# A change to a kernel

A Trainium2 kernel in raw Bass. Each change is traced through the code before it is run; then its result is given, and at the end why.

## The inputs

From the reference program:

~~~python
D_MODEL = 2048
BATCH = 1
SEQ = 128
DEPTH = 1
DEC_BATCH = 1
DEC_SEQ = 256
PAST_LEN = 128
GRID_W = 64
D_MIX = D_MODEL
GLA_WIDTH = D_MIX // 2
GLA_HEADS = 4
GLA_DV = GLA_WIDTH // GLA_HEADS
GLA_DK = GLA_DV // 2
GLA_KDIM = GLA_HEADS * GLA_DK
GLA_RANK = 16
GLA_TAU = 16.0
GLA_CHUNK = 64
HY_WIDTH = D_MIX - GLA_WIDTH
HY_ORDER = 2
HY_SHORT = 3
HY_BANDS = 16
HY_PE_DIM = 1 + 2 * HY_BANDS
HY_FILTER_HIDDEN = 64
HY_TARGET = 1e-2
HY_FAST_PCT = 0.3
HY_SLOW_PCT = 1.5
N_GROUPS = 4
EXP_PER_GROUP = 4
N_EXPERTS = N_GROUPS * EXP_PER_GROUP
TOP_K_IN_GROUP = 2
D_EXPERT = D_MODEL // 4
N_IN_COLS = 2 * GLA_KDIM + 2 * GLA_WIDTH + 2 * GLA_RANK + (HY_ORDER + 1) * HY_WIDTH
EPS = 1e-6
kernel_name = 'hybrid_gla_hyena_hmoe_diffusion_step'
~~~

The reference program's inputs, by name, type and shape:

~~~text
x_prompt: float32 [1, 128, 2048]
x_sample: float32 [1, 256, 2048]
c: float32 [1, 2048]
state_gla_fwd: float32 [1, 1, 4, 128, 256]
state_gla_bwd: float32 [1, 1, 4, 128, 256]
c_ctx: float32 [2048]
w_ada: float32 [1, 2048, 12288]
b_ada: float32 [1, 12288]
g_pre_mix: float32 [1, 2048]
g_post_mix: float32 [1, 2048]
g_pre_ffn: float32 [1, 2048]
g_post_ffn: float32 [1, 2048]
w_in: float32 [1, 2048, 6176]
w_dec_f: float32 [1, 16, 512]
b_dec_f: float32 [1, 512]
w_dec_b: float32 [1, 16, 512]
b_dec_b: float32 [1, 512]
g_gla: float32 [1, 256]
hy_conv_w: float32 [1, 3, 3072]
hy_conv_b: float32 [1, 3072]
hy_w1: float32 [1, 33, 64]
hy_b1: float32 [1, 64]
hy_w2: float32 [1, 64, 64]
hy_b2: float32 [1, 64]
hy_w3: float32 [1, 64, 4096]
hy_freq: float32 [1, 64]
hy_bias: float32 [1, 2, 1024]
g_hy: float32 [1, 1024]
w_out: float32 [1, 2048, 2048]
w_router_grp: float32 [1, 2048, 4]
b_router_grp: float32 [1, 4]
w_router_exp: float32 [1, 2048, 16]
b_router_exp: float32 [1, 16]
w_exp_gate: float32 [1, 16, 2048, 512]
w_exp_up: float32 [1, 16, 2048, 512]
w_exp_down: float32 [1, 16, 512, 2048]
~~~

## The kernel

This version passes the check below. Parts that the changes do not touch are left out, as marked.

~~~python
import math
from contextlib import ExitStack
import numpy as np
import concourse.bass as bass
from concourse import mybir
F32 = mybir.dt.float32
I32 = mybir.dt.int32
ALU = mybir.AluOpType
ACT = mybir.ActivationFunctionType
AX = mybir.AxisListType
P = 128
D = 2048
KT = D // P
SEQ, DEC = 128, 256
NT = (SEQ + DEC) // P
TOK = NT * P
COND = [0, 1, 1]
# ... lines 18 to 22 left out
HALF = HYW // 2
# ... lines 24 to 26 left out
NE = NG * EPG
DE = 512
EPS = 1e-6
NCOL = 512
COL_Q, COL_K, COL_V, COL_G = 0, 512, 1024, 2048
COL_LR, COL_HY = 3072, 3104
SLOT = 4096
RING = 3
BLK = 64
# ... lines 36 to 89 left out
class Engine:
    def __init__(self, eng, step_sem):
        self.e, self.step, self.n, self.last = eng, step_sem, {}, None
    def op(self, ins, sem=None):
        sem = self.step if sem is None else sem
        ins.then_inc(sem, 1)
        self.n[sem.name] = self.n.get(sem.name, 0) + 1
        self.last = (sem, self.n[sem.name])
    def sync(self):
        self.e.wait_ge(*self.last)
ARENA = 26112
MIX = 6144
AT_ARENA = RING * SLOT
AT_HT = AT_ARENA + ARENA
AT_MOD = AT_HT + KT * TOK
AT_GAIN = AT_MOD + 6 * NCOL
MEM = AT_GAIN + 4 * NCOL
MOE_SLOTS = [0, SLOT, 2 * SLOT, 20480, 30720, 12288, 16384, 34816, 38912]
LOADS_A_EXPERT = 6
def build(nc, T):
    ctx = ExitStack()
    with ctx:
        def sb(name, shape, dt=F32):
            return ctx.enter_context(nc.sbuf_tensor("s_" + name, shape, dt))
        sems = {}
        def S(name):
            if name not in sems:
                sems[name] = ctx.enter_context(nc.semaphore(name))
            return sems[name]
        mem = sb("mem", [P, MEM])
        ring_mem = mem[:, 0:AT_ARENA]
        arena = mem[:, AT_ARENA:AT_HT]
        hT = mem[:, AT_HT:AT_MOD].rearrange("p (k t) -> p k t", k=KT)
        mod = mem[:, AT_MOD:AT_GAIN].rearrange("p (q n) -> p q n", q=6)
        gain = mem[:, AT_GAIN:MEM].rearrange("p (q n) -> p q n", q=4)
        base = sb("base", [P, 4 * P + 32])
        masks = sb("masks", [P, 2, P], I32)
        ones = sb("ones", [P, P])
        reset = sb("reset", [P, TOK])
        attm = sb("attm", [P, 2, 2, P])
        sT = sb("sT", [P, KT, 32])
        modT = sb("modT", [P, 2, 2, KT])
        colA = sb("colA", [P, 50])
        colB = sb("colB", [P, 96])
# ... lines 134 to 139 stand in the diff
        tab_i = sb("tab_i", [P, MAXB + 2 + NE], I32)
        idx_i = sb("idx_i", [BLK, 1], I32)
        ident, tri = base[:, 0:P], base[:, P:2 * P]
        sel = base[:, 2 * P:4 * P].rearrange("p (c m) -> p c m", c=2)
        total = base[:, 4 * P:4 * P + 32]
        ps = ctx.enter_context(nc.psum_tensor("ps", [P, 8, NCOL], F32))
        def region(start, *shape, rows=P):
            n = int(np.prod(shape))
            assert start + n <= ARENA, (start, n)
            v = arena[0:rows, start:start + n]
# ... lines 150 to 152 left out
            sizes = dict(zip(names, shape))
            return v.rearrange(f"p ({' '.join(names)}) -> p {' '.join(names)}", **sizes)
        x_sb = region(2 * MIX, NT, D)
        y_sb = region(3 * MIX, NT, D)
        h_tm = region(0, NT, D)
        w1s = region(24576, HID, rows=PE_DIM)
        w2s = region(24640, HID, rows=HID)
        pe_sb = region(24704, TOK, rows=PE_DIM)
        ftmp = region(25088, 2, TOK, rows=HID)
# ... lines 162 to 221 left out
        y_dram = nc.dram_tensor("y_slots", [NE * BLK + 3 * DEC, D], F32).ap()
        gate_dram = nc.dram_tensor("gate_rows", [2, D], F32).ap()
        tok_dram = nc.dram_tensor("tok_of_slot", [(MAXB + 1) * BLK, 1], I32).ap()
        x_rows = [T["x_prompt"][0], T["x_sample"][0, 0:P], T["x_sample"][0, P:2 * P]]
        out_rows = [T["y_prompt"][0], T["y_sample"][0, 0:P], T["y_sample"][0, P:2 * P]]
        uses, used = {}, {b: [] for b in range(8)}
        def nth_read(reader, key):
            names = used[uses[key][0]]
            return sum(reader in uses[k][1] for k in names[:uses[key][2]])
        def wait_read(eng, reader, key):
            eng.wait_ge(S(f"free_{reader}{uses[key][0]}"), nth_read(reader, key))
        def take(pe, bank, key, readers=("dve",)):
            assert key not in uses, key
            if used[bank]:
                for r in uses[used[bank][-1]][1]:
                    wait_read(pe, r, used[bank][-1])
            uses[key] = (bank, readers, len(used[bank]) + 1)
            used[bank].append(key)
        def filled(key):
            return S(f"full{uses[key][0]}")
        def read(eng, key):
            bank, _, nth = uses[key]
            eng.wait_ge(S(f"full{bank}"), nth)
            return bank
# ... lines 246 to 258 stand in the diff
                ins.then_inc(S("ring_used"), 1)
                released.append((S("ring_used"), n))
            else:
                ins.then_inc(filled(key), 1)
                released.append((filled(key), uses[key][2]))
        def w_block(w, row0, col0):
            return w[row0:row0 + 8 * P, col0:col0 + NCOL].rearrange("(k p) n -> p k n", p=P)
        w_ada, w_in, w_out = T["w_ada"][0], T["w_in"][0], T["w_out"][0]
        SCAN = [[(0, None, 0), (1, 0, 1), (2, 2, 3), (3, 3, 4), (4, 4, 5)],
                [(1, None, 0), (0, 0, 1), (5, 2, 3), (4, 3, 4), (3, 4, 5)]]
# ... lines 269 to 276 stand in the diff
        def _(pe):
            mm, tr = nc.tensor.matmul, nc.tensor.transpose
            pe.wait_ge(S("in_base"), 16)
            pe.wait_ge(S("in_rowsA"), 16 * 6)
            take(pe, 5, "colA")
            tr(ps[:, 5, 0:50], rowsA, ident[0:50, 0:50]).then_inc(filled("colA"), 1)
            pe.wait_ge(S("in_rowsB"), 32)
            take(pe, 4, "colB")
            tr(ps[:, 4, 0:96], rowsB, ident[0:96, 0:96]).then_inc(filled("colB"), 1)
# ... lines 286 to 291 stand in the diff
                ada_at[0] += 1
                w = next_slot(pe, w_ada[k * P:(k + 1) * P, third * SLOT:(third + 1) * SLOT])
                for n in range(8):
                    bank, j = ADA_BANK + n // 4, n % 4
                    key = ADA_KEYS[third * 2 + n // 4]
                    if k == 0 and j == 0:
                        take(pe, bank, key)
                    m = mm(ps[32 * j:32 * j + 32, bank, :], sT[:, k, :], w[:, n, :], start=(k == 0),
                           stop=(k == KT - 1), skip_group_check=True)
                    if k == KT - 1 and n == 3:
                        m.then_inc(filled(key), 1)
                slot_done(m, key if k == KT - 1 else None)
            def x_turn(kt):
                take(pe, kt % 2, f"xT{kt}", ("act",))
                for t in range(NT):
                    m = tr(ps[:, kt % 2, t * P:(t + 1) * P], h_tm[:, t, kt * P:(kt + 1) * P], ident)
                m.then_inc(filled(f"xT{kt}"), 1)
            pe.wait_ge(S("sT_ready"), 2)
            for k in range(KT):
                ada_step()
                if k == KT - 8:
                    pe.wait_ge(S("hid_ready"), 1)
                    take(pe, 3, "hid2")
                    mm(ps[0:HID, 3, 0:TOK], w2s, ftmp[:, 1, :], start=True, stop=True).then_inc(filled("hid2"), 1)
                    pe.wait_ge(S("x_scaled"), NT)
                if KT - 8 <= k < KT - 1:
                    for kt in range(3 * (k - KT + 8), min(KT, 3 * (k - KT + 8) + 3)):
                        x_turn(kt)
            def mod_columns(q, bank):
                take(pe, bank, f"modT{q}")
                for m_ in range(4):
                    m = tr(ps[:, bank, m_ * P:(m_ + 1) * P], mod[:, q, m_ * P:(m_ + 1) * P], ident)
                m.then_inc(filled(f"modT{q}"), 1)
            wait_read(pe, "dve", ADA_KEYS[0])
# ... lines 326 to 333 stand in the diff
                    for m_ in range(n):
                        bk = f"{key}_{m_}"
                        if kh == 0:
                            take(pe, banks[m_], bk, readers)
                        for k in range(8):
                            kk = kh * 8 + k
                            if key == "q" and m_ == 0:
                                pe.wait_ge(S("h_modulated"), kk + 1)
                            if kind == "fm":
                                m = mm(ps[:, banks[m_], 0:TOK], v[:, k, m_ * P:(m_ + 1) * P], hT[:, kk, :],
                                       start=(kk == 0), stop=(kk == KT - 1))
                            else:
                                m = mm(ps[:, banks[m_], :], hT[:, kk, m_ * P:(m_ + 1) * P], v[:, k, :],
                                       start=(kk == 0), stop=(kk == KT - 1))
# ... lines 348 to 358 stand in the diff
                j = k % 4
                m = mm(ps[32 * j:32 * j + 32, 4, 0:TOK], wlr[:, k, :], hT[:, k, :], start=(k < 4), stop=(k >= KT - 4),
                       skip_group_check=True)
            m.then_inc(filled("lr"), 1)
            wait_read(pe, "act", "lr")
            pe.wait_ge(S("in_dec"), 128)
            for d in range(2):
                for h in range(HEADS):
# ... lines 367 to 375 stand in the diff
                    take(pe, 4 + t % 2, f"ks{d}{t}", ("act",))
# ... lines 377 to 384 stand in the diff
                for i in range(5):
                    for d in range(2):
                        c = SCAN[d][i][0]
                        r = CHUNK * (c % 2)
                        take(pe, 4 - d, f"upd{h}{i}{d}")
                        m = mm(ps[:, 4 - d, 0:DV], ksT[d][r:r + CHUNK, c // 2, h * DK:(h + 1) * DK],
                               vtm[r:r + CHUNK, c // 2, h * DV:(h + 1) * DV], start=True, stop=True)
                        m.then_inc(filled(f"upd{h}{i}{d}"), 1)
            def gla_scores(h, t):
                take(pe, 5, f"att{h}{t}")
                for d in range(2):
                    m = mm(ps[:, 5, d * P:(d + 1) * P], Bb[d][:, h, t * P:(t + 1) * P],
                           Pb[d][:, h, t * P:(t + 1) * P], start=True, stop=True)
                m.then_inc(filled(f"att{h}{t}"), 1)
            def gla_output(h, t):
                take(pe, t, f"o{h}{t}", ("act", "dve"))
# ... lines 401 to 404 left out
                for d in range(2):
                    mm(ps[:, t, 0:DV], attm[:, t % 2, d, :], vtm[:, t, h * DV:(h + 1) * DV], start=(d == 0),
                       stop=False, skip_group_check=True)
                inter = [(d, c) for d in range(2) for c in (2 * t, 2 * t + 1) if c in STATE_IN[d]]
                for d, c in inter:
                    r = CHUNK * (c % 2)
                    m = mm(ps[r:r + CHUNK, t, 0:DV], Pb[d][:, h, c * CHUNK:(c + 1) * CHUNK],
                           Sst[:, d, STATE_IN[d][c], :], start=False, stop=(d, c) == inter[-1],
                           skip_group_check=True)
                m.then_inc(filled(f"o{h}{t}"), 1)
# ... lines 415 to 421 left out
            def hy_turn(hb, part):
                wait_read(pe, "dve", f"hy{hb}{part}_3")
                for t in range(NT):
# ... lines 425 to 428 left out
                    m.then_inc(filled(key), 1)
            def transform(src, rows, tiles, key, bank, readers):
# ... lines 431 to 434 left out
                m.then_inc(filled(key), 1)
            def filter_taps(ho):
# ... lines 437 to 439 left out
                for t in range(NT):
                    for d in range(2):
                        take(pe, 4 + d, f"f{ho}{t}{d}")
                        mm(ps[:, 4 + d, :], hdn[:, t * P:(t + 1) * P], w3[:, d, :], start=True,
                           stop=True).then_inc(filled(f"f{ho}{t}{d}"), 1)
            def filter_norms(ho):
                pe.wait_ge(S("absf_ready"), NT * (ho + 1))
                for s, q in enumerate(SEQS):
                    take(pe, 4 + s, f"norm{ho}{s}")
                    for t in q["tiles"]:
                        m = mm(ps[:, 4 + s, :], ones[:, :], fs[:, t, :], start=(t == q["tiles"][0]),
                               stop=(t == q["tiles"][-1]))
                    m.then_inc(filled(f"norm{ho}{s}"), 1)
            def filter_spectrum(ho):
# ... lines 454 to 456 left out
                nth = 0
                for q in SEQS:
                    for r in q["re"]:
                        transform(lambda t: fs[:, t, :], r, q["tiles"], f"G{ho}{r}", 4 + nth % 2, ("act",))
                        nth += 1
                    for r in q["im"]:
                        transform(lambda t: ff[:, t, 0, :], r, q["tiles"], f"G{ho}{r}", 4 + nth % 2, ("act",))
                        nth += 1
            def long_conv(ho):
# ... lines 466 to 468 left out
                nth = 0
                for q in SEQS:
                    for re, im in zip(q["re"], q["im"]):
                        for r in (re, im):
# ... lines 473 to 480 stand in the diff
                    for t in q["tiles"]:
                        take(pe, t, f"c{ho}{t}")
                        for r in rows:
# ... lines 484 to 494 stand in the diff
                else:
                    filter_spectrum(ho)
# ... lines 497 to 503 stand in the diff
                    take(pe, kt % 4, f"yT{g}{kt}", ("act",))
                    for t in range(NT):
                        src = gtm[:, t, kt * P:(kt + 1) * P] if g == 0 else \
                            z2[:, t, kt // 4, (kt % 4) * P:(kt % 4 + 1) * P]
                        m = tr(ps[:, kt % 4, t * P:(t + 1) * P], src, ident)
                    m.then_inc(filled(f"yT{g}{kt}"), 1)
# ... lines 510 to 520 stand in the diff
                    key, bank = f"h2T{t}{g}", (0, 1, 2, 4)[g]
                    take(pe, bank, key, ("act" if g % 2 == 0 else "dve",))
                    for i in range(4):
                        kt = 4 * g + i
                        m = tr(ps[:, bank, i * P:(i + 1) * P], h_tm[:, t, kt * P:(kt + 1) * P], ident)
                    m.then_inc(filled(key), 1)
# ... lines 527 to 529 left out
            take(pe, 5, "routerT", ("act",))
            for k in range(KT):
                j = k % 4
                m = mm(ps[32 * j:32 * j + 32, 5, 0:TOK], wr[:, k, :], hT[:, k, :], start=(k < 4), stop=(k >= KT - 4),
                       skip_group_check=True)
            m.then_inc(filled("routerT"), 1)
            def turn_back(t):
                for g in range(4):
                    key, bank = f"h2{t}{g}", (0, 1, 2, 4)[g]
                    take(pe, bank, key, ("act",))
                    for i in range(4):
                        m = tr(ps[:, bank, i * P:(i + 1) * P], hT[:, 4 * g + i, t * P:(t + 1) * P], ident)
                    m.then_inc(filled(key), 1)
# ... lines 543 to 545 left out
            for t in range(NT):
                m = mm(ps[:, 6, t * 32:t * 32 + 32], rT[:, t * P:(t + 1) * P], total, start=True, stop=True,
                       skip_group_check=True)
            m.then_inc(filled("router"), 1)
# ... lines 550 to 560 left out
            m.then_inc(filled("rank"), 1)
# ... lines 562 to 570 left out
            for j in range(LOADS_A_EXPERT):
                pe.sem_inc(S(f"used{j}"), 1)
            pe.sem_inc(S("x_turns"), 1)
# ... lines 574 to 578 left out
            def expert_block(e, b):
                pe.wait_ge(S("he_ready"), b + 1)
                pe.wait_ge(S("x_turned"), b * 2 + 2)
                for kh in range(2):
                    for which in range(2):
                        weights_in(e, 2 * kh + which)
                    for k in range(8):
                        for which in range(2):
# ... lines 587 to 589 left out
                            if k == 7:
                                m.then_inc(S(f"used{2 * kh + which}"), 1)
# ... lines 592 to 602 left out
                for kh in range(2):
# ... lines 604 to 610 left out
                    m.then_inc(S(f"used{4 + kh}"), 1)
# ... lines 612 to 620 left out
            for c in range(2):
                for j in range(4):
                    key = f"gate1{j}{c}"
                    take(pe, 4 * c + j, key)
                    mm(ps[:, 4 * c + j, :], sel[32 * j:32 * j + 2, c, :], mod[32 * j:32 * j + 2, 5, :],
                       start=True, stop=True).then_inc(filled(key), 1)
        @block.sync
        def _(sp):
            sp.dma_start(rowsA[0:16, :], T["c_ctx"].rearrange("(k p) -> k p", p=P)).then_inc(S("in_rowsA"), 16)
            sp.dma_start(rowsA[16:32, :], T["c"][0].rearrange("(k p) -> k p", p=P)).then_inc(S("in_rowsA"), 16)
            sp.dma_start(rowsA[32:40, :], T["g_hy"][0].rearrange("(k p) -> k p", p=P)).then_inc(S("in_rowsA"), 16)
            sp.dma_start(rowsA[40:42, :], T["g_gla"][0].rearrange("(k p) -> k p", p=P)).then_inc(S("in_rowsA"), 16)
# ... lines 633 to 645 stand in the diff
                    w = (wu, wg)[j % 2][e].rearrange("(p k) n -> p k n", k=KT)[:, 8 * (j // 2):8 * (j // 2) + 8, :]
                else:
                    w = wd[e].rearrange("(p k) n -> p k n", k=4)[:, 2 * (j - 4):2 * (j - 4) + 2, :]
# ... lines 649 to 655 stand in the diff
            sp.wait_ge(S("x2_ready"), NT)
            load_weights(0, 4)
            for t in range(NT):
                wait_read(sp, "act", f"h2{t}3")
                sp.dma_start(h_dram[t * P:(t + 1) * P, :], h_tm[:, t, :]).then_inc(S("h_stored"), 16)
            sp.wait_ge(filled("router"), uses["router"][2])
            load_weights(1, 1)
            load_weights(1, 2)
            sp.wait_ge(S("h_stored"), 16 * NT)
            load_weights(0, 5)
            load_weights(1, 0)
            sp.wait_ge(S("tables_ready"), 1)
            for e in range(NE):
                done = sp.value_load(tab_i[0:1, MAXB + 2 + e:MAXB + 3 + e], min_val=1, max_val=MAXB)
                for j in range(LOADS_A_EXPERT):
                    later = LOADS_A_EXPERT * e + j + len(MOE_SLOTS)
                    if later < LOADS_A_EXPERT * NE:
                        sp.wait_ge(S(f"used{j}"), done + 1)
                        sp.nop(nofuse=True)
                        load_weights(*divmod(later, LOADS_A_EXPERT))
            for t in range(NT):
                sp.wait_ge(S("out_ready"), t + 1)
                sp.dma_start(out_rows[t], yga[t][0]).then_inc(S("out_done"), 16)
            sp.wait_ge(S("out_done"), 16 * NT)
        @block.gpsimd
        def _(pool):
            g = Engine(pool, S("pool_step"))
            g.op(nc.gpsimd.memset(sT[:, :, :], 0.0), S("sT_zero"))
            g.op(nc.gpsimd.memset(mod[:, :, :], 0.0), S("rows_zero"))
# ... lines 685 to 690 stand in the diff
            g.op(nc.gpsimd.iota(tok_i[:, :], [[P, NT]], base=0, channel_multiplier=1))
            g.sync()
            g.op(nc.gpsimd.memset(reset[:, :].rearrange("p (c s) -> p c s", s=CHUNK)[:, :, 0:1], 0.0), S("pool_const"))
            pool.wait_ge(S("rows_zero"), 2)
            bias = T["b_ada"][0].rearrange("(q j n) -> j q n", j=4, n=NCOL)
            for c in range(2):
                pool.dma_start(mod[c:P:32, :, :], bias).then_inc(S("in_rows"), 16)
            for i, name in enumerate(("g_pre_mix", "g_post_mix", "g_pre_ffn", "g_post_ffn")):
# ... lines 699 to 701 left out
            pool.dma_start(wlr, w_in[:, COL_LR:COL_LR + 2 * RANK].rearrange("(k p) n -> p k n", p=P)
# ... lines 703 to 710 left out
            for h in range(HEADS):
# ... lines 712 to 719 left out
                for d, name in enumerate(("new_fwd", "new_bwd")):
                    pool.dma_start(T[name][0, 0, h], Sst[:, d, 1, :]).then_inc(S("state_out"), 16)
            for i in range(3):
                rows = slice((NE * BLK) + i * DEC, (NE * BLK) + (i + 1) * DEC)
                pool.dma_start(y_dram[rows, :], T["x_sample"][0]).then_inc(S("y_filled"), 16)
# ... lines 725 to 728 left out
            for hb in range(2):
                for o in range(2):
                    ho = 2 * hb + o
                    cols = slice(hb * HALF, (hb + 1) * HALF)
                    if ho > 0:
                        pool.wait_ge(S("fsd_ready"), NT * ho)
                    if o == 0:
                        pool.dma_start(decay, T["k_decay"][:, :, cols]).then_inc(S("in_decay"), 16)
                    pool.dma_start(w3, w3v[:, :, o, cols]).then_inc(S("in_w3"), 16)
                    pool.dma_start(biasr[0:1, :], T["hy_bias"][0, o:o + 1, cols]).then_inc(S("in_bias"), 16)
            pool.wait_ge(S("mod_ready"), 2)
            for c in range(2):
# ... lines 741 to 746 stand in the diff
            wrg, wre = T["w_router_grp"][0], T["w_router_exp"][0]
            pool.dma_start(wr[:, :, 0:NG], wrg.rearrange("(k p) n -> p k n", p=P)).then_inc(S("in_router"), 16)
# ... lines 749 to 761 stand in the diff
                    pool.indirect_dma_start(
                        out=tok_dram, out_offset=bass.IndirectOffsetOnAxis(ap=slot_i[:, r, t:t + 1], axis=0),
                        in_=tok_i[:, t:t + 1], in_offset=None).then_inc(S("tok_set"), 16)
# ... lines 765 to 785 left out
        def _(act):
            a = Engine(act, S("act_step"))
            A = nc.scalar.activation
            def load(dst, src, sem):
                act.dma_start(dst, src).then_inc(S(sem), 16)
# ... lines 791 to 866 left out
            for hb, part, ho in HYENA_BLOCKS:
# ... lines 868 to 872 left out
                for m_ in range(4):
                    key, c = f"hy{hb}{part}_{m_}", part * 8 + hb * 4 + m_
                    b = read(act, key)
                    a.op(A(hyT[:, m_, :], ps[:, b, 0:TOK], ACT.Identity, bias=colB[:, 72 + c:73 + c],
                           scale=colB[:, 24 + c:25 + c]), freed("act", key))
# ... lines 878 to 948 left out
            act.sem_inc(S("y_read_act"), 1)
            act.sem_inc(S("y_stored"), 1)
            turned(2)
            with act.Fori(0, nblk) as b:
# ... lines 953 to 961 left out
                rows = y_dram[bass.ds(b * BLK, BLK), :].rearrange("r (a c n) -> r a c n", a=2, c=2)
                for c in range(2):
                    act.dma_start(rows[:, :, c, :], ysl[c * BLK:(c + 1) * BLK, :, :]).then_inc(S("y_stored"), 16)
# ... lines 965 to 970 left out
        def _(dve):
# ... lines 972 to 984 left out
            def sine_argument(key, bcol):
# ... lines 986 to 990 left out
                v.op(ve.tensor_scalar(n, u, 1 / (2 * math.pi), MAGIC, ALU.mult, ALU.add))
# ... lines 992 to 994 left out
                v.op(ve.scalar_tensor_tensor(out=u, in0=n, scalar=-TWO_PI_HI, in1=u, op0=ALU.mult, op1=ALU.add))
                v.sync()
                v.op(ve.scalar_tensor_tensor(out=u, in0=n, scalar=-TWO_PI_LO, in1=u, op0=ALU.mult, op1=ALU.add))
# ... lines 998 to 1001 left out
            def mod_row(q):
                b = read(dve, ADA_KEYS[q])
                dve.wait_ge(S("in_rows"), 16 * 10)
                v.op(ve.tensor_tensor(mod[:, q, :], mod[:, q, :], ps[:, b, :], ALU.add), freed("dve", ADA_KEYS[q]))
                if q % 3 == 0:
                    return
                v.sync()
                g = gain[:, {1: 0, 2: 1, 4: 2, 5: 3}[q], :]
                if q % 3 == 1:
                    v.op(ve.scalar_tensor_tensor(out=mod[:, q, :], in0=mod[:, q, :], scalar=1.0, in1=g, op0=ALU.add,
# ... lines 1012 to 1017 stand in the diff
            sine_argument("hid2", 1)
            mod_row(0)
            mod_row(1)
            def mod_columns(q, i):
                b = read(dve, f"modT{q}")
                v.op(ve.tensor_copy(modT[:, i, :, :].rearrange("p c (j m) -> p c j m", j=4),
                                    ps[:, b, :].rearrange("p (m j r) -> p r j m", m=4, j=4)[:, 0:2, :, :]),
                     freed("dve", f"modT{q}"))
            mod_columns(0, 0)
            mod_columns(1, 1)
            v.sync()
            wait_read(dve, "act", f"xT{KT - 1}")
            for kt in range(KT):
                for c, toks in ((0, slice(0, SEQ)), (1, slice(SEQ, TOK))):
# ... lines 1032 to 1037 stand in the diff
                    wait_read(dve, "act", f"la{d}{h}")
                    v.op(ve.tensor_scalar(Pb[d][:, h, :], ps[:, b, 0:TOK], colA[:, 42 + 4 * d + h:43 + 4 * d + h], 0.0,
                                          ALU.add, ALU.min), freed("dve", f"la{d}{h}"))
# ... lines 1041 to 1043 left out
            for d in range(2):
# ... lines 1045 to 1047 left out
                for h in range(HEADS):
                    s = slice(None, None, (1, -1)[d])
                    v.op(ve.tensor_tensor_scan(Bb[d][:, h, s], reset[:, :], Pb[d][:, h, s], 0.0, ALU.mult, ALU.add))
# ... lines 1051 to 1056 stand in the diff
                dve.wait_ge(S("decay_exp"), 3 * (d + 1))
                v.op(ve.tensor_copy(decs[:, d, :, :].rearrange("p h c -> p (h c)"), chunks(Pb[d])[:, :, LAST[d]]))
                v.sync()
                v.op(ve.scalar_tensor_tensor(out=Pb[d], in0=qf, scalar=DK ** -0.5, in1=Pb[d], op0=ALU.mult,
# ... lines 1061 to 1067 stand in the diff
                    if i == 1 and h > 0:
                        dve.wait_ge(S("state_out"), 32 * h)
                    if i == 2:
                        dve.wait_ge(S("in_s0"), 32 * (h + 1))
                    for d in range(2):
# ... lines 1073 to 1075 left out
                        if old is None:
                            v.op(ve.tensor_copy(Sst[:, d, new, :], upd), sem)
                        else:
                            v.op(ve.scalar_tensor_tensor(out=Sst[:, d, new, :], in0=Sst[:, d, old, :],
                                                         scalar=decs[:, d, h, c:c + 1], in1=upd, op0=ALU.mult,
                                                         op1=ALU.add), sem)
# ... lines 1082 to 1148 left out
            def long_conv(ho):
                wait_read(dve, "act", f"G{ho}5")
                for q in SEQS:
                    for re, im in zip(q["re"], q["im"]):
# ... lines 1153 to 1159 left out
                        v.op(ve.tensor_tensor(Yb[:, im, :], Yb[:, im, :], tB, ALU.add), S("Y_ready"))
# ... lines 1161 to 1165 left out
                    b = read(dve, f"c{ho}{t}")
                    dst = zx[:, 0, t, :] if ho % 2 == 0 else z2[:, t, ho // 2, :]
                    v.op(ve.tensor_tensor(dst, ps[:, b, :], zx[:, 1 + ho % 2, t, :], ALU.mult), freed("dve", f"c{ho}{t}"))
# ... lines 1169 to 1174 stand in the diff
                    gla_head(2 * part + 1)
                    if part == 1:
                        inverse_roots(8, NT * HEADS)
                        for t in range(NT):
                            for h in range(HEADS):
                                o, c = gtm[:, t, h * DV:(h + 1) * DV], 8 + t * HEADS + h
# ... lines 1181 to 1195 stand in the diff
                    for i in range(4):
                        kt = 4 * g + i
                        v.op(ve.tensor_scalar(hT[:, kt, t * P:(t + 1) * P], ps[:, b, i * P:(i + 1) * P],
                                              modT[:, 1, COND[t], kt:kt + 1], modT[:, 0, COND[t], kt:kt + 1],
                                              ALU.mult, ALU.add), freed("dve", f"h2T{t}{g}") if i == 3 else None)
            def norm_tile(t):
                wait_read(dve, "act", f"wo3_{t}")
                v.op(ve.tensor_reduce(stat[:, 24 + t:25 + t], stat[:, 36 + 4 * t:40 + 4 * t], AX.X, ALU.add),
                     S("squares_summed"))
                inverse_roots(24 + t, 1)
                if t == 0:
                    dve.wait_ge(S("in_x_again"), 16 * NT)
                v.op(ve.scalar_tensor_tensor(out=x_sb[:, t, :], in0=y_sb[:, t, :], scalar=stat[:, 24 + t:25 + t],
                                             in1=x_sb[:, t, :], op0=ALU.mult, op1=ALU.add), S("x2_ready"))
                if t == 2:
                    h_columns2(0)
# ... lines 1212 to 1219 stand in the diff
                    v.op(ve.tensor_tensor(y_sb[:, t, js], y_sb[:, t, js], ps[:, b, :], ALU.mult), freed("dve", f"wo{nb}_{t}"))
                    if nb == 3:
                        v.sync()
# ... lines 1223 to 1233 left out
            step(ve.tensor_tensor(r_log, lg, br.unsqueeze(1).to_broadcast([P, NT, NG + NE]), ALU.add), freed("dve", "router"))
# ... lines 1235 to 1298 left out
            for name in ("he_ready", "he_turned", "y_read_dve"):
                dve.sem_inc(S(name), 1)
# ... lines 1301 to 1340 left out
def kernel(**inputs):
# ... lines 1342 to 1346 left out
    T = {name: nc.dram_tensor("in_" + name, a.shape, mybir.dt.from_np(a.dtype), kind="ExternalInput").ap()
         for name, a in arrays.items()}
    for name, shape in _OUTS:
        T[name] = nc.dram_tensor("out_" + name, shape, F32, kind="ExternalOutput").ap()
# ... lines 1351 to 1353 left out
~~~

## The check

Each version is built for the chip and then run in the instruction-level simulator with its race detector on. The run must end, and the outputs must be finite and agree with the reference within bounds. A version can fail by a data race, a semaphore race, a deadlock, NaN or inf, wrong values, a read of memory that it has not written, or a refusal by the build. The simulator fills memory that was never written with NaN and refuses most reads of bytes that still belong to an earlier tile.

## Change 1, to the kernel above

~~~diff
--- before.py
+++ after.py
@@ -134,6 +134,7 @@
         hdn = sb("hdn", [HID, TOK])
         stat = sb("stat", [P, 64])
         decs = sb("decs", [P, 2, HEADS, NCH])
+        one_col = sb("one_col", [P, 2, 32])
         slot_i = sb("slot_i", [P, 2, NT], I32)
         wpair = sb("wpair", [P, 2, NT])
         tok_i = sb("tok_i", [P, NT], I32)
@@ -246,13 +247,15 @@
         def freed(reader, key):
             return S(f"free_{reader}{uses[key][0]}")
         loads, released = [], []
-        def slot_view(i):
-            return ring_mem[:, SLOT * (i % RING):SLOT * (i % RING + 1)]
+        def slot_view(slot):
+            return ring_mem[:, SLOT * slot:SLOT * (slot + 1)]
         def next_slot(pe, src):
             i = len(loads)
-            loads.append(src)
-            pe.wait_ge(S(f"ring{i % RING}"), 16 * (i // RING + 1))
-            return slot_view(i).rearrange("p (k n) -> p k n", k=8)
+            slot = i % RING if i < KT else (i - KT + 1) % 2
+            nth = 1 + sum(n == slot for n, _ in loads)
+            loads.append((slot, src))
+            pe.wait_ge(S(f"ring{slot}"), 16 * nth)
+            return slot_view(slot).rearrange("p (k n) -> p k n", k=8)
         def slot_done(ins, key=None):
             if key is None:
                 n = 1 + sum(s is S("ring_used") for s, _ in released)
@@ -269,8 +272,36 @@
         STATE_IN = [{1: 0, 2: 2, 3: 3, 4: 4, 5: 5}, {0: 0, 5: 2, 4: 3, 3: 4, 2: 5}]
         ADA_BANK = 6
         ADA_KEYS = ["ada0", "ada1", "ada2", "ada3", "ada4", "ada5"]
+        CHUNKS, PIECES = 16, 4
+        ADA_SUMS = {("q", 1): 0, ("k", 1): 1, ("v1", 0): 2, ("v1", 1): 3, ("g0", 0): 4, ("g0", 1): 5, ("g1", 0): 6,
+                    ("g1", 1): 7, ("hy00", 0): 8, ("hy00", 1): 9, ("hy01", 1): 10, ("wo0", 1): 11, ("wo1", 0): 12,
+                    ("wo1", 1): 13, ("wo2", 1): 14, ("wo3", 0): 15}
+        PIECES_AFTER = {1: 4, 2: 2, 4: 4, 5: 1, 6: 4, 7: 3, 8: 4, 9: 4, 10: 3, 11: 4, 12: 3, 13: 4, 14: 2, 15: 4,
+                        25: 4, 26: 4, 27: 2, 28: 2, 29: 4, 30: 2}
+        assert sum(PIECES_AFTER.values()) == CHUNKS * PIECES
+        def chunk_place(m):
+            return 2 + m // 4, m // 2 % 2, m % 2
+        def piece_src(n):
+            q, a, b = chunk_place(n // PIECES)
+            rows = n % PIECES * 4 * P
+            cols = q * D + 2 * a * NCOL
+            return w_ada[rows:rows + 4 * P, cols:cols + 2 * NCOL].rearrange("(k p) (j c) -> p k j c", p=P, c=NCOL)[
+                :, :, :, b * 256:(b + 1) * 256]
+        def piece_view(n):
+            at_ = 2 * SLOT + n % 2 * (SLOT // 2)
+            return mem[:, at_:at_ + SLOT // 2].rearrange("p (k n) -> p k n", k=4)
+        def chunk_sums(m):
+            if m % 2 == 0 or m in (1, 13):
+                return mod[:, 0:2, :]
+            at_ = AT_ARENA + (0 if m < 11 else MIX)
+            return mem[:, at_:at_ + 2 * NCOL].rearrange("p (c n) -> p c n", c=2)
+        def wait_chunk_summed(eng, m):
+            if m % 4 == 3:
+                bank, _, nth = uses[ADA_KEYS[2 + m // 4]]
+                eng.wait_ge(S(f"full{bank}"), nth)
+            else:
+                eng.wait_ge(S("chunk_summed"), m + 1 - m // 4)
         HYENA_BLOCKS = [(0, 0, None), (0, 1, None), (0, 2, 0), (1, 1, 1), (1, 0, 2), (1, 2, 3)]
-        HYENA_ADA = [(1, 2), (1, 2), (0, 1), (0, 1), (0, 1), (0, 0)]
         TURNED = {c: f"zx{hb}{part}{NT - 1}" for hb, part, c in HYENA_BLOCKS if c is not None}
         block = ctx.enter_context(nc.Block())
         @block.tensor
@@ -286,6 +317,19 @@
             pe.wait_ge(S("in_mlp"), 16 * 6)
             take(pe, 3, "hid1")
             mm(ps[0:HID, 3, 0:TOK], w1s, pe_sb, start=True, stop=True).then_inc(filled("hid1"), 1)
+            def ada_sum(m):
+                q, a, b = chunk_place(m)
+                key, bank = ADA_KEYS[q], ADA_BANK + q % 2
+                if m % 4 == 0:
+                    take(pe, bank, key)
+                pe.wait_ge(S("chunk_ready"), m + 1)
+                for c in range(2):
+                    for j in range(2):
+                        r = 32 * (2 * a + j)
+                        mi = mm(ps[r:r + 32, bank, b * 256:(b + 1) * 256], one_col[:, c, :],
+                                chunk_sums(m)[:, c, j * 256:(j + 1) * 256], start=(c == 0), stop=(c == 1),
+                                skip_group_check=True)
+                mi.then_inc(filled(key) if m % 4 == 3 else S("chunk_summed"), 1)
             ada_at = [0]
             def ada_step():
                 third, k = divmod(ada_at[0], KT)
@@ -326,8 +370,7 @@
             mod_columns(0, 2)
             pe.wait_ge(S("mod_ready"), 1)
             mod_columns(1, 3)
-            def project(key, kind, w, col0, readers=("act",), ada=(0, 0), between=None,
-                        banks=(0, 1, 2, 3)):
+            def project(key, kind, w, col0, readers=("act",), between=None, banks=(0, 1, 2, 3)):
                 n = 4 if kind == "fm" else NT
                 for kh in range(2):
                     v = next_slot(pe, w_block(w, kh * 8 * P, col0))
@@ -348,11 +391,11 @@
                         if kh == 1 and m_ < n - 1:
                             m.then_inc(filled(bk), 1)
                     slot_done(m, bk if kh == 1 else None)
-                    for _ in range(ada[kh]):
-                        ada_step()
+                    if (key, kh) in ADA_SUMS:
+                        ada_sum(ADA_SUMS[key, kh])
                     if kh == 0 and between:
                         between()
-            project("q", "fm", w_in, COL_Q, ada=(1, 2))
+            project("q", "fm", w_in, COL_Q)
             pe.wait_ge(S("in_lr"), 16)
             take(pe, 4, "lr", ("act",))
             for k in range(KT):
@@ -367,9 +410,9 @@
                     take(pe, 4 + h % 2, f"la{d}{h}", ("act", "dve"))
                     mm(ps[:, 4 + h % 2, 0:TOK], wdec[:, d, h * DK:(h + 1) * DK], lrT,
                        start=True, stop=True).then_inc(filled(f"la{d}{h}"), 1)
-            project("k", "fm", w_in, COL_K, ada=(1, 2))
-            project("v0", "tm", w_in, COL_V, ada=(1, 2))
-            project("v1", "tm", w_in, COL_V + NCOL, ada=(1, 2))
+            project("k", "fm", w_in, COL_K)
+            project("v0", "tm", w_in, COL_V)
+            project("v1", "tm", w_in, COL_V + NCOL)
             for d in range(2):
                 pe.wait_ge(S("ks_ready"), d + 1)
                 for t in range(NT):
@@ -377,8 +420,8 @@
                     for h in range(HEADS):
                         m = tr(ps[:, 4 + t % 2, h * DK:(h + 1) * DK], Tb[d][:, h, t * P:(t + 1) * P], ident)
                     m.then_inc(filled(f"ks{d}{t}"), 1)
-            project("g0", "tm", w_in, COL_G, ada=(1, 2))
-            project("g1", "tm", w_in, COL_G + NCOL, ada=(1, 2))
+            project("g0", "tm", w_in, COL_G)
+            project("g1", "tm", w_in, COL_G + NCOL)
             def gla_updates(h):
                 wait_read(pe, "act", "ks12")
                 wait_read(pe, "act", "v1_2")
@@ -473,8 +516,6 @@
                             transform(lambda t: zx[:, 0, t, :], r, q["tiles"], f"Z{ho}{r}", (4, 5, 0, 1, 2, 3)[nth],
                                       ("dve",))
                             nth += 1
-                for _ in range((2, 2, 1, 0)[ho]):
-                    ada_step()
                 for s, q in enumerate(SEQS):
                     rows = q["re"] + q["im"]
                     pe.wait_ge(S("Y_ready"), 6 * ho + (2, 6)[s])
@@ -484,11 +525,11 @@
                             m = mm(ps[:, t, :], dft[:, INV[r, t], :], Yb[:, r, :], start=(r == rows[0]),
                                    stop=(r == rows[-1]))
                         m.then_inc(filled(f"c{ho}{t}"), 1)
-            for (hb, part, ho), ada in zip(HYENA_BLOCKS, HYENA_ADA):
+            for hb, part, ho in HYENA_BLOCKS:
                 if ho is not None:
                     filter_taps(ho)
                 project(f"hy{hb}{part}", "fm", w_in, COL_HY + part * HYW + hb * HALF, readers=("act", "dve"),
-                        ada=ada, between=None if ho is None else (lambda: filter_norms(ho)))
+                        between=None if ho is None else (lambda: filter_norms(ho)))
                 if ho is None:
                     gla_head(2 * part)
                     gla_head(2 * part + 1)
@@ -497,7 +538,6 @@
                 hy_turn(hb, part)
                 if ho is not None:
                     long_conv(ho)
-            assert ada_at[0] == 3 * KT
             for g in range(2):
                 pe.wait_ge(*((S("ygla_ready"), NT * HEADS), (S("yhy_ready"), NT))[g])
                 for kt in range(8):
@@ -510,11 +550,12 @@
             wait_read(pe, "act", "yT17")
             wait_read(pe, "dve", ADA_KEYS[3])
             mod_columns(3, 4)
-            pe.wait_ge(S("mod_ready"), 3)
-            mod_columns(4, 5)
             for nb in range(4):
+                if nb == 3:
+                    pe.wait_ge(S("mod_ready"), 3)
+                    mod_columns(4, 6)
                 project(f"wo{nb}", "tm", w_out, nb * NCOL, readers=("act", "dve"),
-                        banks=(0, 1, 2, 3) if nb % 2 == 0 else (3, 6, 7))
+                        banks=(0, 1, 2, 3) if nb % 2 == 0 else (3, 4, 5))
             for t in range(NT):
                 pe.wait_ge(S("x2_scaled"), t + 1)
                 for g in range(4):
@@ -633,13 +674,27 @@
             sp.dma_start(rowsA[42:46, :], T["b_dec_f"][0].rearrange("(k p) -> k p", p=P)).then_inc(S("in_rowsA"), 16)
             sp.dma_start(rowsA[46:50, :], T["b_dec_b"][0].rearrange("(k p) -> k p", p=P)).then_inc(S("in_rowsA"), 16)
             sp.dma_start(base[:, :], T["k_base"]).then_inc(S("in_base"), 16)
-            for i, src in enumerate(loads):
-                if i >= RING:
-                    sp.wait_ge(*released[i - RING])
-                v = slot_view(i)
+            pieces = [0]
+            def load_piece():
+                n = pieces[0]
+                pieces[0] += 1
+                if n < 2:
+                    sp.wait_ge(*released[max(i for i in range(KT) if loads[i][0] == 2)])
+                else:
+                    sp.wait_ge(S("piece_used"), n - 1)
+                v = piece_view(n).rearrange("p k (j c) -> p k j c", j=2)
+                for j in range(2):
+                    sp.dma_start(v[:, :, j, :], piece_src(n)[:, :, j, :]).then_inc(S(f"piece{n % 2}"), 16)
+            for i, (slot, src) in enumerate(loads):
+                before = [n for n in range(i) if loads[n][0] == slot]
+                if before:
+                    sp.wait_ge(*released[before[-1]])
+                v = slot_view(slot)
                 if len(src.shape) == 3:
                     v = v.rearrange("p (k n) -> p k n", k=8)
-                sp.dma_start(v, src).then_inc(S(f"ring{i % RING}"), 16)
+                sp.dma_start(v, src).then_inc(S(f"ring{slot}"), 16)
+                for _ in range(PIECES_AFTER.get(i - KT, 0)):
+                    load_piece()
             wu, wg, wd = T["w_exp_up"][0], T["w_exp_gate"][0], T["w_exp_down"][0]
             def load_weights(e, j):
                 if j < 4:
@@ -649,7 +704,10 @@
                 i = (LOADS_A_EXPERT * e + j) % len(MOE_SLOTS)
                 sp.dma_start(weights(e, j), w).then_inc(S(f"w{i}"), 16)
             for s in range(RING):
-                sp.wait_ge(*released[max(i for i in range(len(loads)) if i % RING == s)])
+                if s < 2:
+                    sp.wait_ge(*released[max(i for i in range(len(loads)) if loads[i][0] == s)])
+                else:
+                    sp.wait_ge(S("piece_used"), CHUNKS * PIECES)
                 load_weights(0, s)
             wait_read(sp, "dve", "c32")
             load_weights(0, 3)
@@ -685,6 +743,10 @@
             g.op(nc.gpsimd.memset(gain[:, :, :], 0.0), S("rows_zero"))
             g.op(nc.gpsimd.memset(wdec, 0.0), S("wdec_zero"))
             g.op(nc.gpsimd.memset(ones[:, :], 1.0))
+            g.op(nc.gpsimd.memset(one_col[:, :, :], 0.0))
+            g.sync()
+            for c in range(2):
+                g.op(nc.gpsimd.memset(one_col[:, c, c:c + 1], 1.0), S("one_col"))
             g.op(nc.gpsimd.memset(attm[:, :, :, :], 0.0))
             g.op(nc.gpsimd.memset(reset[:, :], 1.0))
             g.op(nc.gpsimd.memset(zero_i, TOK))
@@ -741,6 +803,13 @@
                 pool.dma_start(gate_dram[c].rearrange("(j n) -> j n", j=4), mod[c:P:32, 2, :]
                                ).then_inc(S("gate_rows"), 16)
             wait_read(pool, "dve", "c32")
+            for t in range(NT):
+                pool.dma_start(x_sb[:, t, :], x_rows[t]).then_inc(S("in_x_again"), 16)
+            pool.wait_ge(S("gate_rows"), 32)
+            wait_read(pool, "act", "yT17")
+            for t in range(NT):
+                pool.dma_start(y_sb[:, t, :], gate_dram[COND[t]:COND[t] + 1, :].broadcast_to([P, D])
+                               ).then_inc(S("in_gate"), 16)
             pool.wait_ge(S("mod_ready"), 4)
             g.op(nc.gpsimd.memset(wr, 0.0))
             g.sync()
@@ -749,13 +818,6 @@
             pool.dma_start(wr[:, :, NG:NG + NE], wre.rearrange("(k p) n -> p k n", p=P)).then_inc(S("in_router"), 16)
             pool.dma_start(br[:, 0:NG], T["b_router_grp"].broadcast_to([P, NG])).then_inc(S("in_router"), 16)
             pool.dma_start(br[:, NG:NG + NE], T["b_router_exp"].broadcast_to([P, NE])).then_inc(S("in_router"), 16)
-            for t in range(NT):
-                pool.dma_start(x_sb[:, t, :], x_rows[t]).then_inc(S("in_x_again"), 16)
-            pool.wait_ge(S("gate_rows"), 32)
-            wait_read(pool, "act", "yT17")
-            for t in range(NT):
-                pool.dma_start(y_sb[:, t, :], gate_dram[COND[t]:COND[t] + 1, :].broadcast_to([P, D])
-                               ).then_inc(S("in_gate"), 16)
             pool.wait_ge(S("slots_ready"), 1)
             for r in range(2):
                 for t in range(NT):
@@ -1012,6 +1074,27 @@
                                                  op1=ALU.mult), S("mod_ready"))
                 else:
                     v.op(ve.tensor_tensor(mod[:, q, :], mod[:, q, :], g, ALU.mult), S("mod_ready"))
+            def ada_chunk(m):
+                if m >= 2:
+                    wait_chunk_summed(dve, m - 2)
+                if m in (1, 13):
+                    wait_chunk_summed(dve, m - 1)
+                for i in range(PIECES):
+                    n = PIECES * m + i
+                    dve.wait_ge(S(f"piece{n % 2}"), 32 * (n // 2 + 1))
+                    for k in range(4):
+                        for c in range(2):
+                            w, scale, o = piece_view(n)[:, k, :], sT[:, 4 * i + k, c:c + 1], chunk_sums(m)[:, c, :]
+                            if i + k == 0:
+                                v.op(ve.tensor_scalar(o, w, scale, None, ALU.mult))
+                            else:
+                                if c == 0:
+                                    v.sync()
+                                last = (k == 3 and c == 1)
+                                v.op(ve.scalar_tensor_tensor(out=o, in0=w, scalar=scale, in1=o, op0=ALU.mult, op1=ALU.add),
+                                     S("piece_used") if last else None)
+                v.sync()
+                dve.sem_inc(S("chunk_ready"), 1)
             inverse_roots(0, NT)
             for t in range(NT):
                 v.op(ve.tensor_scalar(h_tm[:, t, :], x_sb[:, t, :], stat[:, t:t + 1], None, ALU.mult), S("x_scaled"))
@@ -1032,6 +1115,7 @@
                     v.op(ve.tensor_scalar(hT[:, kt, toks], hT[:, kt, toks], modT[:, 1, c, kt:kt + 1],
                                           modT[:, 0, c, kt:kt + 1], ALU.mult, ALU.add),
                          S("h_modulated") if c == 1 else None)
+            ada_chunk(0)
             for d in range(2):
                 for h in range(HEADS):
                     b = read(dve, f"la{d}{h}")
@@ -1051,6 +1135,7 @@
                 v.sync()
                 last = chunks(Bb[d])[:, :, LAST[d]:LAST[d] + 1].to_broadcast([P, HEADS * NCH, CHUNK])
                 v.op(ve.tensor_tensor(chunks(Tb[d]), last, chunks(Bb[d]), ALU.subtract), S("decay_sums"))
+            ada_chunk(1)
             wait_read(dve, "act", "q_3")
             wait_read(dve, "act", "k_3")
             for d in range(2):
@@ -1061,7 +1146,10 @@
                                              op1=ALU.mult))
                 v.op(ve.tensor_tensor(Bb[d], kf, Bb[d], ALU.mult))
                 v.op(ve.tensor_tensor(Tb[d], kf, Tb[d], ALU.mult), S("ks_ready"))
-            mod_row(2)
+            for m in range(2, 10):
+                ada_chunk(m)
+                if m == 5:
+                    mod_row(2)
             mod_row(3)
             def state_updates(h):
                 for i in range(5):
@@ -1169,6 +1257,8 @@
             for hb, part, ho in HYENA_BLOCKS:
                 if ho is not None:
                     filters(ho)
+                elif part == 1:
+                    ada_chunk(10)
                 short_conv(hb, part)
                 if ho is None:
                     gla_head(2 * part)
@@ -1181,15 +1271,11 @@
                                 v.op(ve.tensor_scalar(o, o, stat[:, c:c + 1], None, ALU.mult), S("ygla_ready"))
                 else:
                     long_conv(ho)
-                if ho == 2:
-                    mod_row(4)
-                    mod_row(5)
             inverse_roots(20, NT)
             for t in range(NT):
                 z = z2[:, t, :, :].rearrange("p a b -> p (a b)")
                 v.op(ve.tensor_scalar(z, z, stat[:, 20 + t:21 + t], None, ALU.mult), S("yhy_ready"))
             mod_columns(3, 0)
-            mod_columns(4, 1)
             def h_columns2(t):
                 for g in (1, 3):
                     b = read(dve, f"h2T{t}{g}")
@@ -1212,8 +1298,19 @@
                 inverse_roots(28 + t, 1)
                 v.op(ve.tensor_scalar(h_tm[:, t, :], x_sb[:, t, :], stat[:, 28 + t:29 + t], None, ALU.mult),
                      S("x2_scaled"))
+            ada_chunk(11)
+            ada_chunk(12)
             dve.wait_ge(S("in_gate"), 16 * NT)
             for nb in range(4):
+                if nb == 1:
+                    mod_row(4)
+                    ada_chunk(13)
+                if nb == 2:
+                    ada_chunk(14)
+                    ada_chunk(15)
+                if nb == 3:
+                    mod_columns(4, 1)
+                    mod_row(5)
                 js = slice(nb * NCOL, (nb + 1) * NCOL)
                 for t in range(NT):
                     b = read(dve, f"wo{nb}_{t}")
~~~

### Trace

1. Hunks in order.
- `one_col` [P, 2, 32]: new SBUF, 256 bytes per partition.
- `next_slot`: three-slot ring for the first 16 loads, then slots 0 and 1 alternating.
- New tables: `ADA_SUMS`, `PIECES_AFTER`, `piece_src`, `piece_view` (the third slot in halves), `chunk_sums` (`mod[:, 0:2]` or arena), `wait_chunk_summed`.
- PE: `ada_sum` on banks 6/7 replaces `ada_step` after the first 16.
- PE end: `modT4` moves to bank 6 at nb == 3; odd `wo` uses banks 3, 4, 5.
- SP: `load_piece`, semaphores `piece0/1` and `piece_used`; MoE load 2 waits for 64 pieces.
- Pool: `one_col` memsets; x and gate reloads move ahead of the `mod_ready` 4 wait.
- DVE: `ada_chunk` calls; `mod_row` and `mod_columns` move.

2. Ring. Load 16 has slot (0+1)%2 = 1; load 17 slot 0; load 18 slot 1; load 47 slot 0. Slot 2 held loads 2, 5, 8, 11, 14. SP waits on the last earlier release of the same slot, and PE waits 16 times the use count of the slot. For load 16 the last slot-1 user is load 13, and for load 17 it is load 15. The counts agree, so the ring closes.

3. Pieces. The `PIECES_AFTER` running total is 4, 6, 10, 11, 15, 18, 22, 26, 29, 33, 36, 40, 42, 46, 50, 54, 56, 58, 62, 64, equal to 16·4. A piece is 4·2·256 = 2048 floats per partition, half a slot. Piece 8 reuses the half of piece 6 after `piece_used` ≥ 7, and seven uses include piece 6. Two DMAs give 32, and DVE waits `32 * (n // 2 + 1)`. Piece n+2 is not issued until piece n was consumed, so two laps never share a semaphore in flight. The first two pieces wait for load 14's release. This closes.

4. Arithmetic. Chunk m names q = 2 + m//4, a, b; columns are q·2048 + 1024a + 512j + 256b. The matmul puts them at row quadrant 32(2a+j), columns 256b, with row c selected by `one_col[:, c, c:c + 1]` = 1. `bias` uses the same j and q layout. `start` on c = 0 clears bits for the whole bank in that quadrant. Could the b = 1 half spoil the b = 0 half? The Trainium skill's PSUM page says bits are cleared and not data, and the c = 1 matmul follows at once in the same columns, so b = 0 keeps its finished sums. Values close.

5. DVE dependencies within a chunk. At i+k = 0 both c accumulators are written. At each later k, `v.sync()` precedes c = 0 and waits for the previous c = 1 op, also when that op signalled `piece_used`, because `last` records that semaphore. At the end `v.sync()` precedes `sem_inc(S("chunk_ready"), 1)`. Read-after-write is fenced.

6. `one_col`. No printed line waits on `S("one_col")`. Is PE ordered after the memsets? Pool later runs `iota`, then `g.sync()`, before issuing the `in_rows` DMAs; `mod_row(0)` waits for those, and PE reaches `ada_sum(0)` behind modulation that depends on it. The overview pages call the Pool queue FIFO per core, and both instructions span all partitions. It is an indirect ordering, weak in appearance but present.

7. Counting `chunk_summed`. Sums with m%4 ≠ 3 increment it. For m = 0 the wait is 1, for m = 10 it is 11-2 = 9 (0, 1, 2, 4, 5, 6, 8, 9, 10: nine), for m = 12 it is 13-3 = 10, for m = 13 it is 11. For m = 11 the wait is on bank 6's third fill, ada4, since the uses are ada0, ada2, ada4. Correct.

8. Deadlock near the end. DVE runs chunks 11 and 12 before wo0. PE needs chunk 11 after wo0 kh1 and chunk 12 after wo1 kh0. Chunk 13 waits for sum 12, and wo1 kh0 does not need wo0 to be read, its banks being 3, 4, 5. `mod_row(4)` needs sum 11. `mod_columns(4, 6)` needs `mod_ready` 3, from `mod_row(4)` at nb == 1. Pieces 52 to 55 come after loads 26 and 27, which wait only on wo0 releases. The gate DMAs no longer sit behind `mod_ready` 4, which would have blocked `in_gate`. h2T bank 4 waits for wo3_1, read before `norm_tile(2)`. No cycle appears in the printed lines.

9. Reuse of the sum buffers. `chunk_sums` returns `mod[:, 0:2, :]` for `m % 2 == 0 or m in (1, 13)`. So 0, 1, 2 share one buffer, and so do 12, 13, 14. `ada_chunk` waits `wait_chunk_summed(dve, m - 2)`, plus m-1 only `if m in (1, 13)`. Then chunk 13 waits for sum 12 properly. Chunk 14 waits only for sum 12, `chunk_summed` ≥ 10, although chunk 13's sums lie in the same bytes. Does something else order sum 13's reads before chunk 14's first write?

10. Tracing 14. PE runs wo1 kh1, whose last matmul fills wo1_2 through `slot_done`, and only then `ada_sum(13)`, whose last matmul increments `chunk_summed` to 11. DVE after chunk 13 reads wo1_0, wo1_1, wo1_2 and enters nb == 2. The wo1_2 fill precedes sum 13 on PE, so it carries no completion of sum 13. Then come `chunk_summed` ≥ 10 and `piece0`. Piece 56 is issued by SP after load 28, slot 1, whose predecessor is load 26, wo1 kh0; load 27 waited on wo0_2; `piece_used` is DVE's own. None of these follows sum 13. The first chunk-14 op, `tensor_scalar(o, w, scale, ...)`, writes `mod[:, 0, :]` while PE's four matmuls may still read it. Every line between them is printed, and no wait orders the pair.

11. The same at chunk 2. It waits for sum 0 only (`chunk_summed` ≥ 1), while sum 1 reads `mod[:, 0:2]` after k's kh1. DVE waits on `q_3`, `k_3` and `decay_exp`; k_3's fill precedes sum 1. Pieces 8 and 9 follow load 4, released by k kh0. Whether ACT reads a later projection before `decay_exp` is in omitted lines, so this earlier pair is possible and not certain. Chunk 3 onward alternates mod and arena, where m-2 suffices for the same-buffer predecessor.

12. Remaining places. `one_col` growth is small. Whether arena offsets 0 and `MIX` are free for odd chunks lies in omitted region lines. `wr` memset still follows `mod_ready` 4.

13. Weighing. Counts, ring, values and deadlock close. The unordered pair DVE write / PE read of `mod[:, 0:2]` at chunks 13 and 14 holds on every schedule as an absence of ordering; chunk 1 and 2 may be met earlier with the same kind of fault. Timing would probably give right numbers, but the race detector looks for ordering. The forecast is a data race in SBUF.

Verdict before the run: it fails with a data race (chance of passing: 14 in 100).

### Result

The version failed with a data race.

~~~text
RaceCondition: Single-core race (core 0)
WRITE(s_mem) without proper synchronization with prior op READ(s_mem) which is PE instruction #345, but this WRITE is only synchronized with PE instructions through #344.
Prior Instruction I-486 :  PE Matmult wait:S[chunk_ready]>=2 out=[dt.float32@ps_set+3328:[[4096, 32], [1, 256]]] in=[dt.float32@s_mem_set+44544:[[49664, 128], [1, 256]], dt.float32@s_one_col_set:[[64, 128], [1, 32]]] start_tensor_calc=True stop_tensor_calc=False tile_size=(128, 32) tile_position=(0, 0) 
Current Instruction I-5971 : DVE TensorScalarPtr wait:S[piece0]>=160 out=[dt.float32@s_mem_set+44544:[[49664, 128], [1, 512]]] in=[dt.float32@s_mem_set+8192:[[49664, 128], [1, 512]], dt.float32@s_sT_set:[[512, 128], [1, 1]]] op0=AluOpType.mult reverse0=False op1=AluOpType.bypass reverse1=False apply_transpose=False is_tensor_scalar_addr=False is_scalar_tensor_tensor=False is_tensor_tensor_scan=False negate_second_output=False  update:S[dve_step]++1
~~~

## Trying a fix

Step 11 found this pair: `chunk_ready` >= 2 marks PE #345 as the first matmul of sum 1, `piece0` >= 160 marks piece 8, chunk 2's first write, and offset 44544 is `mod[:, 0:2, :]`. Step 10's chunk 14 after sum 13 has the same slip, so both need the m-1 wait.

~~~diff
--- before.py
+++ after.py
@@ -1078,5 +1078,5 @@
                 if m >= 2:
                     wait_chunk_summed(dve, m - 2)
-                if m in (1, 13):
+                if m in (1, 2, 13, 14):
                     wait_chunk_summed(dve, m - 1)
                 for i in range(PIECES):
~~~

Chunk 2 now waits for `chunk_summed` >= 2 and chunk 14 for 11, each reached by the last matmul of the sum that reads the buffer. Sum 1 needs only chunk 1 and load 19, sum 13 only chunk 13 and load 27, so neither wait closes a cycle. The run stopped at chunk 2, so the arena buffers at offsets 0 and `MIX`, whose other users are partly left out, are untested and the main risk. Chance of passing: 77 in 100.

The patched version passed the check.

The run confirms the m-1 waits; the patched version was not run on a chip. It cures the fault and gives up only the overlap of chunks 2 and 14 with the sums before them. The wait at 14 was not tested alone. "only chunk 13 and load 27" is false: by the numbering of "load 19" it is load 43, and both sums also need earlier PE work and bank reads. `one_col` still has no direct wait.

## Why change 1 failed

A buffer's rewrite must be ordered after the latest read of that buffer. The rule is in the code and the message: a wait on the sum two chunks back does not cover a read by the sum just before. Before the change PE summed in PSUM straight from the ring slots, whose reloads waited for `released`, so no such buffer existed. A chip is exposed too: the Trainium skill's architecture page calls unsynchronized concurrent access to the same memory a real hazard. Damage there is not run.

The trace in hindsight. The forecast was right. Step 9 found the defect, `m - 2` against a shared buffer; step 11 named the reported pair as possible, because the `decay_exp` lines are left out, and the message settles that doubt. Step 10's pair, chunk 14 against sum 13, is a second instance by the printed lines; it was never reported, and the patched version orders it too. Step 10's "Every line between them is printed" cannot be seen from the print alone: lines 1223 to 1233, which follow `v.sync()` in the `wo` loop, are left out. Its "PE's four matmuls may still read it" is false of `mod[:, 0, :]`: only the two matmuls with c = 0 read that row, and the other two read `mod[:, 1, :]`.

Step 11, "Chunk 3 onward alternates mod and arena", is false: 12, 13 and 14 all use `mod`, and m-2 fails at 14, as step 10 itself shows. Step 6, "The overview pages call the Pool queue FIFO", is false: the PSUM and TensorE pages say so. Its indirect order rests partly on left-out lines. Step 12 also leaves the arena offsets to left-out lines; the passing run met no fault there. Step 4, "the c = 1 matmul follows at once", is false: c is the outer loop, so the other j's matmul, in another quadrant, comes between; the sums still close. Steps 8, 10 and 11 number the loads from load 16 (`i - KT`), unlike steps 2 and 3, without saying so.

To carry over. When buffers are handed out by an irregular table and a rewrite waits by a fixed lag, list each index's latest predecessor in the same buffer and check that the wait, or some other ordering, covers that predecessor's read.
